# A change to a kernel

A Trainium2 kernel in Tile. Each change is traced through the code before it is run; then its result is given, and at the end why.

## The inputs

From the reference program:

~~~python
D_MODEL = 1024
BATCH = 1
SEQ = 256
DEPTH = 1
HEAD_DIM = 64
ROPE_DIM = HEAD_DIM // 4
ROPE_THETA = 500000.0
DIFF_HEADS = 4
DIFF_V_DIM = 2 * HEAD_DIM
NSA_HEADS = 8
NSA_KV_HEADS = 2
NSA_GROUP = NSA_HEADS // NSA_KV_HEADS
N_BRANCH = 3
CMP_BLOCK = 32
CMP_STRIDE = 16
CMP_HIDDEN = 4 * HEAD_DIM
SEL_BLOCK = 64
SEL_TOP_N = 16
WINDOW = 512
D_FF = 2816
Q_BLOCK = 128
SEL_Q_CHUNK = 64
MIX_WIDTH = DIFF_HEADS * DIFF_V_DIM + NSA_HEADS * HEAD_DIM
IN_SIZES = (DIFF_HEADS * 2 * HEAD_DIM, DIFF_HEADS * 2 * HEAD_DIM, DIFF_HEADS * DIFF_V_DIM,
            NSA_HEADS * HEAD_DIM) + (NSA_KV_HEADS * HEAD_DIM,) * 6 + (NSA_HEADS * N_BRANCH,)
IN_WIDTH = sum(IN_SIZES)
EPS = 1e-6
NEG_INF = -1e30
FORCE_SCORE = 1e9
DEPTH_2 = 2
ATTN_HEADS = 16
ATTN_KV_HEADS = 4
ATTN_GROUP = ATTN_HEADS // ATTN_KV_HEADS
ATTN_HEAD_DIM = 64
ATTN_Q_DIM = ATTN_HEADS * ATTN_HEAD_DIM
ATTN_KV_DIM = ATTN_KV_HEADS * ATTN_HEAD_DIM
ATTN_IN_DIM = ATTN_Q_DIM + 2 * ATTN_KV_DIM
WINDOW_2 = 128
def setup_inputs(seed=0):
    out = dict(first_inputs(seed))
    for name, value in second_inputs(seed + 1).items():
        if name != "x":
            out[name + "_2"] = value
    return out
def setup_inputs(seed=0):
    import zlib
    import numpy as np
    out = dict(_drawn_inputs(seed))
    spreads = {}
    factors = {'lambda_k1': 8.0,
     'lambda_q2': 8.0,
     'cmp_pe_k': 8.0,
     'attn_q_gain_2': 7.648,
     'attn_k_gain_2': 8.0,
     'gdn_norm_2': 3.486,
     'ffn_conv_b_2': 5.572,
     'attn_sinks_2': 8.0}
    for name, (base, spread) in spreads.items():
        noise = np.random.default_rng([zlib.crc32(name.encode()), seed]).standard_normal(out[name].shape)
        drawn = base * np.exp(spread * noise) if base else spread * noise
        out[name] = jnp.asarray(drawn.astype(out[name].dtype))
    for name, factor in factors.items():
        out[name] = (out[name] * factor).astype(out[name].dtype)
    return out
~~~

## The kernel

This version passes the check below. Parts that the changes do not touch are left out, as marked.

~~~python
import numpy as np
from contextlib import ExitStack, nullcontext
import concourse.bass as bass
import concourse.tile as tile
from concourse import mybir
from concourse._compat import with_exitstack
F32 = mybir.dt.float32
BF16 = mybir.dt.bfloat16
F32R = mybir.dt.float32r
I32 = mybir.dt.int32
AF = mybir.ActivationFunctionType
OP = mybir.AluOpType
AX = mybir.AxisListType
PSUM = bass.MemoryType.PSUM
DRAM = bass.MemoryType.DRAM
LAG = 5
NRAW = 3
NBIG = 12
U = 1.3
LEAD = 8
ALT = 'tr', 'lin', 'xn'
CMP = 15.0, 3.0, 0.8
W2K = dict(ws=(4, 4), wp=(2, 2), wt=(2, 1), wa=(2, 1))
NORM = 8.0
EPS = 1e-6
HALVES = slice(0, 64), slice(64, 128)
DEC = "c0", 2.0
CHAIN = 0.85
FILL = "z1", "v0", "kq1", "oa", "z2", "v1", "z3"
ENG = dict(z1=2, v0=3, oa=3, z2=2, z3=2, v1=3)
PRI = dict()
MP = 0, 1
MAGIC = 1597463007.0
BIG = 1e30
INV_FREQ = [1.0, 0.1939227432012558, 0.03760603070259094, 0.007292664609849453,
            0.0014142135623842478, 0.00027424818836152554, 5.3182957344688475e-05,
            1.0313385246263351e-05]
def split_bits(v, bits):
    m, e = np.frexp(v)
    hi = np.ldexp(np.round(m * 2.0 ** bits), int(e) - bits)
    return float(hi), v - hi
def host_consts():
    p = np.arange(128)
    cols, at = [], {}
    def put(name, a):
        a = np.asarray(a, np.float32).reshape(128, -1)
        at[name] = (sum(c.shape[1] for c in cols), a.shape[1])
        cols.append(a)
    put("idn", np.eye(128))
    causal = np.where(p[None, :] <= p[:, None], 0.0, -BIG)
    put("mask", np.concatenate([np.zeros((128, 128)), np.where(p[None, :] > p[:, None], 0.0, -BIG), causal], 1))
# ... lines 52 to 65 left out
    for b in (16,):
        s, d = p[:, None], p[None, :]
        m = (s // (2 * b) == d // (2 * b)) & (s // b % 2 == 0) & (d // b % 2 == 1)
        put(f"lv{b}", np.where(m, -1.0, 0.0) + np.eye(128))
    put("tri", (p[:, None] <= p[None, :]))
    y = np.arange(2)[None, :, None]
    s = np.arange(16)[None, None, :]
# ... lines 73 to 75 left out
    put("mb", np.where(p[:, None] // 16 == np.arange(8)[None, :], 0.5, 0.0))
    return np.ascontiguousarray(np.concatenate(cols, 1)), at
class Kern:
    def __init__(self, ctx, tc, ins, at, out):
        self.tc, self.nc, self.i, self.out = tc, tc.nc, ins, out
        nc = self.nc
        def pool(n, b, **k):
            return ctx.enter_context(tc.tile_pool(name=n, bufs=b, **k))
        self.per = pool("per", 1)
        self.raw = pool("raw", NRAW)
        self.wk = pool("wk", 2)
        self.k = self.flip = 0
        self.turns = {}
        self.alt = False
        self.sm = pool("sm", 2)
        self.big = pool("big", NBIG)
        self.ps = pool("ps", 2, space=PSUM)
        self.dr = pool("dr", 1, space=DRAM)
        self.units, self.gains, self.pend = {}, {}, set()
        self.ahead = LAG
        self.turn = 0
        self.x = [self.per.tile([128, 1024], F32, name=f"x{t}") for t in range(2)]
        for t in range(2):
            nc.sync.dma_start(self.x[t], ins["x"][0, t * 128:t * 128 + 128, :])
        cst = self.per.tile([128, ins["consts"].shape[1]], F32, name="cst")
        nc.sync.dma_start(cst, ins["consts"])
        self.c = {n: cst[:, o:o + w] for n, (o, w) in at.items()}
        self.idn = self.c["idn"]
        self.xTh = self.per.tile([128, 8, 256], F32R, name="xTh")
        self.xTl = self.per.tile([128, 8, 256], F32R, name="xTl")
        self.r = [None, None]
        self.junk = self.per.tile([128, 512], BF16, name="junk")
    def slot(self, name, dt=F32):
        t = self.big.tile([128, 2048], dt, name=name, tag="big")
        if name != "u":
            self.nc.gpsimd.memset(t[:, 0:1].bitcast(F32), 0.0)
        return t
    def work(self, tag, *sh):
        k = self.side(tag)
        t = self.wk.tile([128, 512], F32, name=f"{tag}{k}", bufs=W2K[tag][k])
        if not sh:
            return t
        pat = " ".join("abcd"[:len(sh)])
        n = int(np.prod(sh))
        return t[:, :n].rearrange(f"p ({pat}) -> p {pat}", **dict(zip("abcd", sh))) if len(sh) > 1 else t[:, :n]
    def small(self, name, n, bufs=1, dt=F32):
        sh = [128, n] if isinstance(n, int) else [128, *n]
        return self.sm.tile(sh, dt, name=f"{name}_{self.k}", bufs=bufs)
    def mid(self, name, n=1024, bufs=1, dt=F32):
        return self.wk.tile([128, n], dt, name=f"{name}_{self.side(name)}", bufs=bufs)
    def on(self, k, gen):
        while True:
            was, self.k = self.k, k
            r = next(gen, None)
            self.k = was
            if r is None:
                return
            yield r
    def side(self, tag):
        if tag not in ALT or not self.alt:
            return self.k
        self.turns[tag] = self.turns.get(tag, 1) ^ 1
        return self.turns[tag]
    def bank(self, tag, k=None):
        q = self.ps.tile([128, 512], F32, name=f"{tag}{self.side(tag)}", bufs=2)
        return q if k is None else q.rearrange("p (k n) -> p k n", k=k)
    def unit(self, W, k0, nk, c0, ncol, rows=None, shared=False, eng=None):
        key = (W.tensor.name, W.offset, k0, c0)
        if shared:
            self.pend ^= {key}
        if key in self.units:
            return self.units[key]
        nc = self.nc
        n = nk * ncol
        raw = self.raw.tile([128, 1024], F32, name="raw")
        def v(t):
            return t[:, :n].rearrange("p (k c) -> p k c", c=ncol)
        if rows is None:
            nc.sync.dma_start(v(raw), W[k0 * 128:(k0 + nk) * 128, c0:c0 + ncol]
                              .rearrange("(k p) c -> p k c", p=128))
        else:
            for j, r in enumerate(rows):
                nc.sync.dma_start(raw[j * 64:j * 64 + 64, :ncol], W[r:r + 64, c0:c0 + ncol])
        u = self.slot("u", F32R)
        hi, lo = u[:, :1024], u[:, 1024:]
        with self.sooner("u"):
            nc.scalar.copy(hi[:, :n], raw[:, :n])
            (eng or nc.vector.tensor_tensor)(lo[:, :n], raw[:, :n], hi[:, :n], op=OP.subtract)
        self.units[key] = (v(hi), v(lo))
        return self.units[key]
    def sooner(self, what):
        n = PRI.get(what, 0)
        return self.tc.high_priority(n) if n else nullcontext()
    def pick(self, what):
        n = ENG.get(what, 0)
        v, g = self.nc.vector.tensor_tensor, self.nc.gpsimd.tensor_tensor
        def sub(lo, raw, hi, op):
            self.turn += 1
            (g if n and self.turn % n == 0 else v)(lo, raw, hi, op=op)
        return sub
    def gain(self, g):
        key = (g.tensor.name, g.offset)
        if key not in self.gains:
            t = self.wk.tile([128, 1024], F32, name="gb")
            self.nc.sync.dma_start(t, g[None, :].to_broadcast([128, 1024]))
            self.gains[key] = t
        return self.gains[key]
    def bcast_load(self, pool, name, src, n):
        t = pool.tile([128, n], F32, name=name)
        self.nc.sync.dma_start(t, src[None, :].to_broadcast([128, n]))
        return t
    def split(self, hi, lo, src, col=None):
        if col is None:
            self.nc.scalar.copy(hi, src)
            self.nc.vector.tensor_tensor(lo, src, hi, op=OP.subtract)
        else:
            self.nc.scalar.activation(hi, src, AF.Copy, scale=col)
            self.nc.vector.scalar_tensor_tensor(lo, src, col, hi, op0=OP.mult, op1=OP.subtract)
    def mm3(self, out, xh, xl, wh, wl, first, last):
        mm = self.nc.tensor.matmul
        mm(out, xh, wh, start=first, stop=False)
        mm(out, xh, wl, start=False, stop=False)
        mm(out, xl, wh, start=False, stop=last)
    def rsqrt1(self, s, inv, post, keep):
        g = self.nc.gpsimd
        c = post / inv ** 0.5
        y = self.small(keep, 1, 2)
        h, p = (self.small(f"r{n}", 1) for n in "hp")
        g.tensor_scalar(y.bitcast(I32), s.bitcast(I32), -0.5, MAGIC + np.log2(c) * 2.0 ** 23,
                        op0=OP.mult, op1=OP.add)
        g.tensor_scalar(h, s, -0.5 / c ** 2, None, op0=OP.mult)
        for _ in range(3):
            g.tensor_scalar(p, y, y[:, 0:1], h[:, 0:1], op0=OP.mult, op1=OP.mult)
            g.tensor_scalar(y, p, 1.5, y[:, 0:1], op0=OP.add, op1=OP.mult)
        return y
    def rsqrtn(self, ss, inv, eps, keep=None):
        g = self.nc.gpsimd
        n = ss.shape[1]
        a, p = (self.small(f"r{k}{n}", n) for k in "ap")
        y = self.small(keep, n, 2) if keep else self.small(f"ry{n}", n)
# ... lines 216 to 224 left out
    def rsqrtv(self, ss, eps):
        v = self.nc.vector
        a, y, p = (self.small(f"v{k}", ss.shape[1]) for k in "ayp")
        v.tensor_scalar(a, ss, eps, None, op0=OP.add)
        v.tensor_scalar(y.bitcast(I32), a.bitcast(I32), -0.5, MAGIC, op0=OP.mult, op1=OP.add)
        for _ in range(3):
            v.scalar_tensor_tensor(p, y, -0.5, y, op0=OP.mult, op1=OP.mult)
            v.tensor_tensor(p, p, a, op=OP.mult)
            v.scalar_tensor_tensor(y, p, 1.5, y, op0=OP.add, op1=OP.mult)
        return y
    def row_rsqrt(self, src, post=1.0, keep="ry"):
        nc = self.nc
        ss = [self.small(f"ss{h}", 1) for h in range(2)]
        junk = self.junk
        for h in range(2):
            nc.scalar.activation(junk, src[h], AF.Square, accum_out=ss[h])
        s = self.small("ss", 1)
        nc.gpsimd.tensor_scalar(s, ss[0], ss[1][:, 0:1], EPS * 1024.0, op0=OP.add, op1=OP.add)
        return self.rsqrt1(s, 1.0 / 1024.0, post, keep)
    def prenorm(self, t, g, late):
        nc = self.nc
        x, gb = self.x[t], self.gain(g)
# ... lines 247 to 260 left out
    def transposes(self, srcs):
        p, n = srcs[0].shape
        q = self.bank("tr")
        v = q[:n, :len(srcs) * p].rearrange("n (k p) -> n k p", p=p)
        for j, s in enumerate(srcs):
            self.nc.tensor.transpose(v[:, j, :], s, self.idn[:p, :p])
        return v
    def post_norm(self, t, q, g, scale):
        nc = self.nc
        gb = self.gain(g)
        y = self.mid("xn")
        r = self.row_rsqrt(q, scale)
        sl = [slice(0, 512), slice(512, 1024)]
        for h in range(2):
            nc.vector.tensor_tensor(y[:, sl[h]], q[h], gb[:, sl[h]], op=OP.mult)
        for h in range(2):
            nc.vector.scalar_tensor_tensor(self.x[t][:, sl[h]], y[:, sl[h]], r[:, 0:1],
                                           self.x[t][:, sl[h]], op0=OP.mult, op1=OP.add)
    def residual(self, t, q):
        for h in range(2):
            self.residual_half(t, h, q[h])
    def residual_half(self, t, h, q):
        xs = self.x[t][:, h * 512:h * 512 + 512]
        self.nc.vector.tensor_tensor(xs, q, xs, op=OP.add)
    def linA(self, t, W, c0, ncol, evac, eng=None):
        q = self.bank("lin")
        nk = 2 if ncol > 128 else 8
        for k0 in range(0, 8, nk):
            wh, wl = self.unit(W, k0, nk, c0, ncol, shared=True, eng=eng)
            for k in range(nk):
                kk = k0 + k
# ... lines 292 to 297 left out
    def linK(self, t, W, kts, hh, hl, fin, rows=None, k_off=0, eng=None):
        q = [self.bank("lin") for _ in range(2)]
        for n, k in enumerate(kts):
            wh, wl = self.unit(W, k + k_off, 1, 0, 1024, rows(k) if rows else None, shared=True, eng=eng)
            xh, xl = (z[k // 8][:, k % 8, t * 128:t * 128 + 128] for z in (hh, hl))
            for h in range(2):
                s = slice(h * 512, h * 512 + 512)
                self.mm3(q[h], xh, xl, wh[:, 0, s], wl[:, 0, s], n == 0, n == len(kts) - 1)
            if n == len(kts) - 1:
                fin(t, q)
            yield U
    def linH(self, t, W, kts, hh, hl, fin, rows):
        us = []
        for h in range(2):
            q = self.bank("lin")
            for n, k in enumerate(kts):
                if h == 0:
                    us.append(self.unit(W, k, 1, 0, 1024, rows(k), shared=True))
                xh, xl = (z[0][:, k, t * 128:t * 128 + 128] for z in (hh, hl))
                s = slice(h * 512, h * 512 + 512)
# ... lines 318 to 321 left out
    def linB(self, W, ct, eng=None):
        v = self.bank("lin", 2)
        mm = self.nc.tensor.matmul
        for k0 in (0, 4):
            wh, wl = self.unit(W, k0, 4, ct * 128, 256, eng=eng)
            for j in range(2):
                for k in range(4):
# ... lines 329 to 336 left out
    def conv(self, acc, g, taps, bias):
        nc, n = self.nc, len(taps)
        if bias is None:
            nc.scalar.activation(acc, g, AF.Copy, scale=taps[-1])
        else:
            nc.scalar.activation(acc, g, AF.Identity, bias=bias, scale=taps[-1])
        for d in range(1, n):
            nc.vector.scalar_tensor_tensor(acc[:, d:], g[:, :256 - d], taps[n - 1 - d], acc[:, d:],
                                           op0=OP.mult, op1=OP.add)
    def columns(self, name, rows):
        n = sum(r.shape[0] for r in rows)
        a = self.work("wa", 128)
        o = 0
        for r in rows:
            self.nc.sync.dma_start(a[o:o + r.shape[0], :], r)
            o += r.shape[0]
        q = self.transposes([a[:n, :]])
        c = self.per.tile([128, n], F32, name=name)
        self.nc.scalar.copy(c, q[:, 0, :])
        return c
    def ffn_setup(self):
        i = self.i
        self.fcv = [self.columns(f"cv{l}", [i["ffn_conv_2"][l].rearrange("k (c p) -> (k c) p", p=128),
                                            i["ffn_conv_b_2"][l].rearrange("(c p) -> c p", p=128),
                                            i["gdn_norm_2"]])
                    for l in range(2)]
        self.gnc = self.fcv[0][:, 96:97]
    def glu_lead(self, t, st):
        if "uT" not in st:
            st["uT"] = self.slot("uT").rearrange("p (k n) -> p k n", k=8)
        for c0 in range(0, LEAD * 128, 512):
            def evac(q, c0=c0):
                tmp = self.work("wa")
                self.nc.scalar.activation(tmp, q, AF.Copy, scale=self.r[t][:, 0:1])
                p = self.transposes([tmp[:, j * 128:j * 128 + 128] for j in range(4)])
                self.nc.scalar.copy(st["uT"][:, c0 // 128:c0 // 128 + 4, t * 128:t * 128 + 128], p)
            yield from self.linA(t, st["Wu"], c0, 512, evac)
    def rms_row(self):
        nc = self.nc
        p = self.bank("tr")
        for t in range(2):
            d = self.work("wa", 128)
            nc.gpsimd.tensor_scalar(d, self.idn, self.r[t][:, 0:1], None, op0=OP.mult)
            nc.tensor.matmul(p[:, t * 128:t * 128 + 128], self.c["tri"][:, 127:128].to_broadcast([128, 128]), d,
                             start=True, stop=True)
        row = self.wk.tile([128, 256], F32, name="rrow", bufs=1)
        nc.scalar.copy(row, p[:, 0:256])
        return row[:, None, :].to_broadcast([128, 2, 256])
    def glu_both(self, st):
        nc = self.nc
        row = self.rms_row()
        hh, hl = st["hh"], st["hl"] = [], []
        setups = st.get("setups", [])
        for c in range(0, st["FF"] // 128, 2):
            if setups and c >= 4:
                setups.pop(0)()
            if c % 8 == 0:
                for z, n in ((hh, "hh"), (hl, "hl")):
                    z.append(self.slot(n, F32R).rearrange("p (k n) -> p k n", k=8))
            self.flip ^= 1
            self.k = self.flip
            g = self.linB(st["Wg"], c)
            sg = self.work("ws", 2, 256)
            if "conv" in st:
                cv = self.fcv[st["conv"]]
# ... lines 402 to 410 left out
            if c >= LEAD:
                nc.gpsimd.tensor_tensor(sg, sg, row, op=OP.mult)
            u = st["uT"][:, c:c + 2, :] if c < LEAD else self.linB(st["Wu"], c)
            h = self.work("wp", 2, 256)
            nc.vector.tensor_tensor(h, sg, u, op=OP.mult)
            self.split(*(z[c // 8][:, c % 8:c % 8 + 2, :] for z in (hh, hl)), h)
            yield 4 * U if c < LEAD else 8 * U
    def glu(self, t, st):
        yield from self.glu_lead(t, st)
        yield lambda: self.glu_both(st)
        yield from self.linK(t, st["Wd"], range(st["FF"] // 128), st["hh"], st["hl"], st["fin"])
    def rope_tables(self, tabs, r):
        out = [self.small(f"rt{k}", 16) for k in range(2)]
        for o, z in zip(out, tabs):
            self.nc.gpsimd.tensor_scalar(o, z, r, None, op0=OP.mult)
        return out
    def rope(self, q, d, cos, sin):
        nc = self.nc
        sh = list(q.shape[:-1]) + [16]
        n = int(np.prod(sh[1:]))
        a = self.mid("ra", 128)[:, :n]
# ... lines 432 to 443 left out
    def mask(self, t, kind):
        m = self.c["mask"].rearrange("p (b n) -> p b n", n=128)
        return m[:, 2:3] if t == 0 else m[:, kind::2 - kind]
    def scores(self, lhs, rhs, nk):
        v = self.bank("tr")[:, :len(lhs) * nk].rearrange("p (h k) -> p h k", k=nk)
        for j, (a, b) in enumerate(zip(lhs, rhs)):
            self.nc.tensor.matmul(v[:, j, :], a, b, start=True, stop=True)
        return v
    def softmax(self, q, mask, scale=None, sink=None):
        nc = self.nc
        H, nk = q.shape[1:]
        s = self.work("ws", H, nk)
        mx, nm, rs, r = (self.small(n, 4, 4) for n in ("mx", "nm", "rs", "rr"))
# ... lines 457 to 475 left out
    def probsT(self, s):
        H, nk = s.shape[1:]
        nb = nk // 128
        p = self.transposes([s[:, h, b * 128:b * 128 + 128] for b in range(nb) for h in range(H)])
        o = self.work("wp", nb * H, 128)
        self.nc.any.tensor_copy(o, p)
        return o.rearrange("p (b h) n -> p b h n", b=nb)
    def pipelined(self, items, depth=2):
        q = []
        for start, finish in items:
            q.append((finish, start()))
            yield 1.5
            if len(q) >= depth:
                f, a = q.pop(0)
                f(a)
                yield 1.2
        for f, a in q:
            f(a)
            yield 1.2
    def kv_pair(self, qT, kT, v, on, mask, first, last, scale=(None, None), sink=(None, None),
                gate=(None, None)):
        nc = self.nc
        hg, nk = len(qT[0]), kT[0].shape[1]
        nb = nk // 128
        def start():
            q = [self.bank("tr")[:, :hg * nk].rearrange("p (h k) -> p h k", k=nk) for _ in range(2)]
            for j in range(hg):
                for g in range(2):
                    nc.tensor.matmul(q[g][:, j, :], qT[g][j], kT[g], start=True, stop=True)
            out = []
            for g in range(2):
                s, r = self.softmax(q[g], mask, scale[g], sink[g])
                if gate[g] is not None:
                    nc.vector.tensor_tensor(r[:, :hg], r[:, :hg], gate[g], op=OP.mult)
                out.append((s, r))
            return out
        def finish(a):
            pT = []
            for s, r in a:
                for j in range(hg):
                    nc.vector.tensor_scalar(s[:, j, :], s[:, j, :], r[:, j:j + 1], None, op0=OP.mult)
                pT.append(self.probsT(s))
            for kb in range(nb):
                for g in range(2):
                    nc.tensor.matmul(on(g), v[g][kb], pT[g][:, kb], start=(first and kb == 0),
                                     stop=(last and kb == nb - 1), skip_group_check=True)
        return start, finish
    def mix_setup(self):
        nc, i = self.nc, self.i
        l4 = self.work("wa", 4, 64)
        for j, n in enumerate(("lambda_q1", "lambda_k1", "lambda_q2", "lambda_k2")):
            nc.sync.dma_start(l4[:, j, :], i[n][0][None, :].to_broadcast([128, 64]))
        pr = self.work("wa", 2, 64)
        nc.vector.tensor_tensor(pr, l4[:, 0::2, :], l4[:, 1::2, :], op=OP.mult)
        sm = self.sm.tile([128, 2], F32, name="lsum")
        nc.vector.tensor_reduce(sm, pr, axis=AX.X, op=OP.add)
        nc.scalar.activation(sm, sm, AF.Exp)
        self.lam = self.per.tile([128, 1], F32, name="lam")
        nc.vector.tensor_scalar(self.lam, sm[:, 0:1], sm[:, 1:2], 0.8 - 0.6, op0=OP.subtract, op1=OP.add)
        self.subln = self.bcast_load(self.per, "subln", i["diff_subln"][0], 128)
        nc.vector.tensor_scalar(self.subln, self.subln, 0.8, None, op0=OP.mult)
        self.w2 = self.per.tile([128, 2, 2, 64], F32, name="w2")
        for j, n in enumerate(("cmp_k_w2", "cmp_v_w2")):
            nc.sync.dma_start(self.w2[:, j], i[n][0].rearrange("(k p) c -> p k c", p=128))
        self.pe = self.columns("pe", [i[n][0].rearrange("(k a) d -> k (a d)", a=2)
                                      for n in ("cmp_pe_k", "cmp_pe_v")])
    def split_slots(self, st):
        for n in ("mh", "ml"):
            st[n] = [self.slot(n, F32R).rearrange("p (k n) -> p k n", k=8)]
    def carve(self, tiles):
        tiles = list(tiles)
        o = 2048
        cur = None
        def take(*sh):
            nonlocal o, cur
            n = int(np.prod(sh))
            if o + n > 2048:
                cur, o = tiles.pop(0), 0
            v = cur[:, o:o + n]
            o += n
            return v.rearrange("p (a b) -> p a b", a=sh[0]) if len(sh) == 2 else v
        return take
    def mix_alloc(self, st):
        take = self.carve([self.slot(f"mx{k}") for k in range(3)])
        st["qdT"] = [take(4, 128) for _ in range(2)]
        st["kdT"] = take(4, 256)
        st["dv"] = [take(512) for _ in range(2)]
        st["nqT"] = [take(4, 128) for _ in range(2)]
        st["kT"] = [take(256) for _ in range(2)]
        st["v"] = [[take(128) for _ in range(2)] for _ in range(2)]
        st["gate"] = [take(8, 3) for _ in range(2)]
        st["vcB"] = take(8, 64)
        self.split_slots(st)
        st["kcvc"] = self.dr.tile([256, 256], F32, name="kcvc")
    def mixer(self, t, st):
# ... lines 571 to 573 left out
        W = i["w_in"][0]
# ... lines 575 to 577 left out
        rh = self.small("rh", 1)
        nc.gpsimd.tensor_scalar(rh, r, 0.5, None, op0=OP.mult)
        nk = 128 * (t + 1)
        mask = self.mask(t, 0)
        def heads(dst_of):
            def evac(q):
                d = self.work("wa")
                nc.scalar.activation(d, q, AF.Copy, scale=r)
                self.rope(q.rearrange("p (h d) -> p h d", d=64), d.rearrange("p (h d) -> p h d", d=64), cos, sin)
                p = self.transposes([d[:, j * 128:j * 128 + 128] for j in range(4)])
                nc.any.tensor_copy(dst_of, p)
            return evac
        def ev_dv(q):
            nc.scalar.activation(st["dv"][t], q, AF.Copy, scale=r)
        def ev_nq(q):
            d = self.work("wa")
            dv = d.rearrange("p (i g d) -> p g i d", i=4, g=2)
            qv = q.rearrange("p (g i d) -> p g i d", g=2, i=4)
            nc.scalar.activation(dv, qv, AF.Copy, scale=r)
            self.rope(qv, dv, cos, sin)
            p = self.transposes([d[:, j * 128:j * 128 + 128] for j in range(4)])
            nc.any.tensor_copy(st["nqT"][t], p)
        def kv_branch(q, b):
            d = self.mid("kr", 128, 2)
            nc.scalar.activation(d, q[:, 0:128], AF.Copy, scale=r)
            self.rope(q[:, 0:128].rearrange("p (h d) -> p h d", d=64), d.rearrange("p (h d) -> p h d", d=64), cos, sin)
            p = self.transposes([d])
            nc.any.tensor_copy(st["kT"][b][:, ts], p[:, 0, :])
            nc.scalar.activation(st["v"][b][t], q[:, 128:256], AF.Copy, scale=r)
        def ev_4(q):
            d = self.work("wa", 256)
            nc.scalar.activation(d, q[:, 0:256], AF.Copy, scale=r)
            nc.sync.dma_start(st["kcvc"][ts, :], d)
            kv_branch(q[:, 256:512], 0)
        def ev_5(q):
            kv_branch(q[:, 0:256], 1)
            g = st["gate"][t]
            nc.scalar.activation(g, q[:, 256:280].rearrange("p (h b) -> p h b", b=3), AF.Tanh, scale=rh[:, 0:1])
            nc.vector.tensor_scalar(g, g, 0.5, 0.5, op0=OP.mult, op1=OP.add)
        def rows(k):
            return None if k < 4 else (512 + (k - 4) * 64, 768 + (k - 4) * 64)
        def proj(*chunks):
            for c0, ev in chunks:
                yield from self.linA(t, W, c0, min(512, 2840 - c0), ev)
        def spare():
            if t == 1:
                yield CMP[0]
                yield from self.compress(st)
        yield from proj((2048, ev_4))
        yield from merge(spare(), self.mix_rest(t, st, proj, heads, ev_dv, ev_nq, ev_5, nk, mask, rows))
    def mix_rest(self, t, st, proj, heads, ev_dv, ev_nq, ev_5, nk, mask, rows):
        ts = slice(t * 128, t * 128 + 128)
        yield from proj((0, heads(st["qdT"][t])), (512, heads(st["kdT"][:, :, ts])), (1024, ev_dv))
        yield from merge(self.diff(t, st, nk, mask), proj((1536, ev_nq), (2560, ev_5)))
        out = self.linK(t, self.i["w_out"][0], range(8), st["mh"], st["ml"], st["fin"], rows)
        yield from self.nsa(t, st, nk, mask)
        yield from out
# ... lines 635 to 639 left out
            def start():
                pr = []
                for m in range(2):
                    rw = slice(m * 64, m * 64 + 64)
                    q = self.scores([st["qdT"][t][rw, h0 + j, :] for j in range(hg)],
                                    [st["kdT"][rw, h0 + j, :nk] for j in range(hg)], nk)
                    pr.append(self.softmax(q, mask))
                return pr
# ... lines 648 to 664 left out
        yield from self.pipelined([item(h0) for h0 in range(0, 4, hg)])
# ... lines 666 to 683 left out
        def on(h0):
            def get(g):
                if not box:
                    box.append(self.bank("lin"))
                return box[0][HALVES[g], h0 * 128:(h0 + hg) * 128]
            return get
        items = []
# ... lines 691 to 706 left out
    def compress(self, st):
# ... lines 708 to 725 left out
        for a, n in enumerate(("cmp_k_w1", "cmp_v_w1")):
            for k0 in range(0, 16, 4):
                raw = self.raw.tile([128, 1024], F32, name="raw")
# ... lines 729 to 754 left out
        kb = self.sm.tile([128, 32], F32, name="kcB", bufs=1)
# ... lines 756 to 793 left out
    def swa_setup(self):
# ... lines 795 to 798 left out
        self.nsink = self.per.tile([128, 16], F32, name="nsink")
        nc.vector.tensor_scalar(self.nsink, self.sink, -1.0, None, op0=OP.mult)
        pi = self.sm.tile([128, 2], I32, name="pos_i")
        nc.sync.dma_start(pi, i["positions_2"][0].rearrange("(t p) -> p t", p=128))
        pf = self.sm.tile([128, 2], F32, name="pos_f")
        nc.vector.tensor_copy(pf, pi)
        sh = [128, 2, 8]
        a, k = (self.sm.tile(sh, F32, name=n) for n in ("ang", "angk"))
# ... lines 807 to 816 left out
        hp = self.sm.tile([128, 1], F32, name="halfpi")
        nc.vector.memset(hp, float(np.pi / 2))
        ab = self.sm.tile(sh, F32, name="anga")
        nc.vector.scalar_tensor_tensor(ab, a, -1.0, a, op0=OP.mult, op1=OP.max)
        self.cs2 = self.per.tile([128, 2, 2, 16], F32, name="cs2")
# ... lines 822 to 824 left out
    def swa(self, t, st):
# ... lines 826 to 833 left out
        W = i["attn_w_in_2"][0]
        cos, sin = self.cs2[:, 0, t, :], self.cs2[:, 1, t, :]
        r = self.r[t][:, 0:1]
        def ev_q(ch):
            def evac(q):
# ... lines 839 to 847 left out
                rq = st["rq", t, ch] = self.rsqrtn(ss, 1.0, 64.0 * EPS, "rq")
                nc.gpsimd.tensor_scalar(rq, rq, r, None, op0=OP.mult)
                p = self.transposes([d[:, j * 128:j * 128 + 128] for j in range(4)])
                nc.any.tensor_copy(st["qT"][t][:, ch * 4:ch * 4 + 4, :], p)
            return evac
        def ev_kv(q):
# ... lines 854 to 863 left out
            rk = self.rsqrtn(ss, 1.0 / 64.0, EPS)
            nc.gpsimd.tensor_scalar(rk, rk, r, None, op0=OP.mult)
            nc.vector.tensor_tensor(dv, dv, rk[:, :, None].to_broadcast([128, 4, 64]), op=OP.mult)
            p = self.transposes([d[:, j * 128:j * 128 + 128] for j in range(2)])
            nc.any.tensor_copy(st["kT"][:, :, ts], p)
        def rows(k):
            p, j = divmod(k, 4)
            return ((8 * p + j) * 64, (8 * p + 4 + j) * 64)
# ... lines 872 to 878 left out
    def swa_heads(self, t, st, p):
# ... lines 880 to 883 left out
        def on(h0):
            def get(g):
                if not box:
                    box.append(self.bank("lin"))
                return box[0][HALVES[g], h0 * 128:(h0 + hg) * 128]
            return get
        items = []
        for h0 in range(0, 4, hg):
            items.append(self.kv_pair(
                [[st["qT"][t][r, p * 4 + h0 + j, :] for j in range(hg)] for r in HALVES],
                [st["kT"][r, p, :nk] for r in HALVES],
# ... lines 895 to 897 left out
                sink=[[z[:, kv * 4 + h0:kv * 4 + h0 + hg] for z in (self.sink, self.nsink)] for kv in (2 * p, 2 * p + 1)]))
        yield from self.pipelined(items)
        ts = slice(t * 128, t * 128 + 128)
        self.split(st["mh"][0][:, p * 4:p * 4 + 4, ts], st["ml"][0][:, p * 4:p * 4 + 4, ts],
                   box[0].rearrange("p (k n) -> p k n", n=128))
        yield 1.0
    def gdn_setup(self):
        nc, i = self.nc, self.i
        self.dtb = self.bcast_load(self.per, "dtb", i["gdn_dt_bias_2"][0], 16)
        self.nal = self.bcast_load(self.per, "nal", i["gdn_a_log_2"][0], 16)
        nc.scalar.activation(self.nal, self.nal, AF.Exp)
        nc.vector.tensor_scalar(self.nal, self.nal, -1.0, None, op0=OP.mult)
        self.gcv = self.columns("gcv", [i["gdn_conv_2"][0].rearrange("k (c p) -> (k c) p", p=128)])
    def gdn_alloc(self, st):
        st["gcD"] = [self.dr.tile([16, 128], F32, name=f"gcD{z}") for z in range(2)]
        st["beta"] = self.sm.tile([128, 2, 16], F32, name="beta", bufs=1)
        for n in ("gc", "ngc", "eg", "sc", "kq", "oh", "ol", "sz", "M", "Q"):
            st[n] = {}
    def gdn_slots(self, st, hf):
        for n in "MQ":
            st[n][hf] = self.slot(n).rearrange("p (h n) -> p h n", h=16)
    def gdn_ba(self, t, st, q):
        nc, g = self.nc, self.nc.gpsimd
        def sm(n):
            return self.small(n, 16)
        be = st["beta"][:, t]
        nc.scalar.activation(be, q[:, 0:16], AF.Tanh, scale=0.5)
        g.tensor_scalar(be, be, 0.5, 0.5, op0=OP.mult, op1=OP.add)
        xa, e, d, s, s2 = (sm(f"sp{k}") for k in range(5))
        nc.vector.tensor_tensor(xa, q[:, 16:32], self.dtb, op=OP.add)
        nc.vector.scalar_tensor_tensor(e, xa, -1.0, xa, op0=OP.mult, op1=OP.max)
        nc.scalar.activation(e, e, AF.Exp, scale=-1.0)
        g.tensor_scalar(xa, xa, 0.0, None, op0=OP.max)
        g.tensor_scalar(d, e, 2.0, None, op0=OP.add)
        nc.vector.reciprocal(d, d)
        g.tensor_tensor(s, e, d, op=OP.mult)
        g.tensor_tensor(s2, s, s, op=OP.mult)
        g.tensor_scalar(d, s2, 1.0 / 15.0, None, op0=OP.mult)
        for k in (13, 11, 9, 7, 5, 3):
            nc.vector.scalar_tensor_tensor(d, d, 1.0 / k, s2, op0=OP.add, op1=OP.mult)
        nc.vector.scalar_tensor_tensor(d, d, 1.0, s, op0=OP.add, op1=OP.mult)
        nc.vector.scalar_tensor_tensor(d, d, 2.0, xa, op0=OP.mult, op1=OP.add)
        gg = sm("gg")
        g.tensor_tensor(gg, d, self.nal, op=OP.mult)
        p = self.bank("tr")
        nc.tensor.matmul(p[:, 0:16], self.c["tri"], gg, start=True, stop=True)
        nc.tensor.matmul(p[:, 16:32], self.c["tri"][:, 127:128].to_broadcast([128, 128]), gg, start=True, stop=True)
        gc, ngc, eg = sm("gc"), sm("ngc"), sm("eg")
        nc.vector.tensor_copy(gc, p[:, 0:16])
        nc.vector.tensor_scalar(ngc, p[:, 0:16], -1.0, None, op0=OP.mult)
        if t == 0:
            nc.vector.tensor_tensor(eg, p[:, 16:32], gc, op=OP.subtract)
            nc.scalar.activation(eg, eg, AF.Exp)
        else:
            nc.scalar.activation(eg, gc, AF.Exp)
            st["neg"] = sm("neg")
            g.tensor_scalar(st["neg"], eg, -1.0, None, op0=OP.mult)
        tp = self.transposes([gc])
        gT = self.mid("kr", 128, 2)
        nc.scalar.copy(gT[:16, :], tp[:, 0, :])
        nc.sync.dma_start(st["gcD"][t], gT[:16, :])
        st["gc"][t], st["ngc"][t], st["eg"][t] = gc, ngc, eg
    def lin_z(self, t, st, ch):
        nc, hf = self.nc, ch // 2
        if hf not in st["sz"]:
            z = self.slot("sz")
            st["sz"][hf] = [z[:, :1024], z[:, 1024:]]
        d = st["sz"][hf][t][:, ch % 2 * 512:ch % 2 * 512 + 512]
        def evac(q):
            th = self.work("wa")
            nc.scalar.activation(th, q, AF.Tanh, scale=0.5)
            nc.vector.scalar_tensor_tensor(d, th, 1.0, q, op0=OP.add, op1=OP.mult)
        yield from self.linA(t, self.i["gdn_w_in_2"][0], 4096 + ch * 512, 512, evac, self.pick(f"z{ch}"))
    def gdn(self, t, st):
        i = self.i
        if "gcD" not in st:
            self.gdn_alloc(st)
        yield from self.linA(t, i["gdn_w_in_2"][0], 6144, 32, lambda q: self.gdn_ba(t, st, q))
        yield from self.lin_z(t, st, 0)
        yield lambda: self.gdn_both(st)
        self.gdn_gate(t, st, 1)
        yield from self.linK(t, i["gdn_w_out_2"][0], range(8), st["oh"][1], st["ol"][1], st["fin"], k_off=8)
    def gdn_conv_pair(self, ct, eng=None):
        nc, cv = self.nc, self.gcv
        self.flip ^= 1
        self.k = self.flip
        g = self.linB(self.i["gdn_w_in_2"][0], ct, eng)
        a = self.work("ws", 2, 256)
        for j in range(2):
            self.conv(a[:, j, :], g[:, j, :], [cv[:, k * 32 + ct + j:k * 32 + ct + j + 1] for k in range(4)], None)
        return a
    def gdn_kq(self, st, hf):
        nc = self.nc
        st["ss", hf] = ss = self.sm.tile([128, 2, 2, 4], F32, name="kqss", bufs=2)
# ... lines 992 to 1025 left out
        def core(hf):
            yield from self.gdn_keys(st, hf)
            yield from self.gdn_base(st, hf)
        def lag(g, t=4 * U):
            yield t
            yield from g
        def z(*chs):
            def tile_z(t):
                for ch in chs:
                    yield from self.lin_z(t, st, ch)
            return merge(self.on(0, tile_z(0)), self.on(1, lag(tile_z(1))))
        def then(*gs):
            for g in gs:
                yield from g
        def out_a():
            yield from merge(*(self.on(t, lag(g) if t else g) for t, g in enumerate(
                self.linK(t, i["gdn_w_out_2"][0], range(8), st["oh"][0], st["ol"][0], self.residual, eng=self.pick("oa"))
                for t in range(2))))
        def gate_a():
            for t in range(2):
                self.gdn_gate(t, st, 0)
                yield 4.0
        def decays(hf):
            self.gdn_slots(st, hf)
            for t in range(2):
                yield from self.gdn_decay(t, st, hf)
        def main(g):
            return self.on(0, g)
        def extra(g):
            return self.on(1, g)
        done = set()
        def after(flag, g):
            while flag not in done:
                yield 0.5
            yield from g
        def mark(flag, g):
            yield from g
            done.add(flag)
# ... lines 1064 to 1086 left out
    def gdn_keys(self, st, hf):
        nc, g = self.nc, self.nc.gpsimd
        kq = st["kq"][hf]
        M, Q = st["M"][hf], st["Q"][hf]
        st["kt"] = self.wk.tile([128, 4, 128], F32, name="kt", bufs=1)
# ... lines 1092 to 1129 left out
    def gdn_base(self, st, hf):
        nc = self.nc
        M = st["M"][hf]
# ... lines 1133 to 1153 left out
        T = tb.rearrange("p (i k) -> p i k", k=16)
# ... lines 1155 to 1170 left out
    def gdn_merges(self, st, hf):
# ... lines 1172 to 1176 left out
        R = [slice(32 * b, 32 * b + 32) for b in range(4)]
        def banks():
            return [self.bank("tr", 16) for _ in range(2)]
        Y = self.work("wp", 16, 32)
# ... lines 1181 to 1201 left out
        Y = self.work("wp", 16, 32)
# ... lines 1203 to 1219 left out
        for z in range(2):
# ... lines 1221 to 1227 left out
            Y = self.work("wp", 8, 64)
# ... lines 1229 to 1235 left out
    def gdn_apply(self, st, hf):
# ... lines 1237 to 1239 left out
        for t in range(2):
            ro, sc = ro_[t], st["sc"][t, hf]
            ts = slice(t * 128, t * 128 + 128)
            for q in range(2):
                hs = slice(q * 4, q * 4 + 4)
                X = X0[:, (t * 2 + q) * 4:(t * 2 + q) * 4 + 4, :]
                if t == 1:
                    p = self.bank("tr", 4)
                    for j in range(2):
                        nc.tensor.matmul(p[:, 2 * j:2 * j + 2, :], kq[:, q * 2 + j, ts],
                                         S1[:, q * 4 + 2 * j:q * 4 + 2 * j + 2, :], start=True, stop=True)
                    for j in range(4):
# ... lines 1252 to 1255 left out
                    for j in range(2):
                        nc.tensor.matmul(p[:, 2 * j:2 * j + 2, :], kq[:, 4 + q * 2 + j, ts],
                                         S1[:, q * 4 + 2 * j:q * 4 + 2 * j + 2, :], start=True, stop=True)
                    qs = self.work("wt", 4, 128)
# ... lines 1260 to 1264 left out
                for j in range(4):
                    nc.tensor.matmul(p[:, j, :], X[:, j, :], ro[:, q * 4 + j, :], start=True, stop=True)
                u = self.work("wp", 4, 128)
                nc.scalar.copy(u, p)
                if t == 0:
# ... lines 1270 to 1274 left out
                    for j in range(2):
                        nc.tensor.matmul(p[:, 2 * j:2 * j + 2, :], kt[:, q * 2 + j, :], ud[:, 2 * j:2 * j + 2, :],
                                         start=True, stop=True)
                    nc.scalar.copy(S1[:, hs, :], p)
                yield 2.0
                p = self.bank("tr", 4)
                for j in range(4):
                    nc.tensor.matmul(p[:, j, :], Q[:, t * 8 + q * 4 + j, :], u[:, j, :], start=True, stop=True)
                if t == 0:
                    nc.any.tensor_copy(ro[:, hs, :], p)
# ... lines 1285 to 1289 left out
            for h in range(8):
                nc.scalar.activation(junk[:, h % 4 * 128:h % 4 * 128 + 128], ro[:, h, :], AF.Square, accum_out=ss[:, h:h + 1])
            g = nc.gpsimd
            f = self.small("of", 8, 4)
            g.tensor_tensor(ss, ss, sc["q2"], op=OP.mult)
# ... lines 1295 to 1298 left out
    def gdn_gate(self, t, st, hf):
# ... lines 1300 to 1308 left out
        for q in range(2):
            p = self.transposes([ro[:, q * 4 + j, :] for j in range(4)])
            self.split(*(st[n][hf][0][:, q * 4:q * 4 + 4, ts] for n in ("oh", "ol")), p, self.gnc)
    def prog(self, t, stages):
        for st in stages:
            self.prenorm(t, st["pre"], st.get("late", True))
            yield NORM
            yield from st["run"](t, st)
        self.nc.sync.dma_start(self.out[0, t * 128:t * 128 + 128, :], self.x[t])
    def build(self, upto=99, first=0):
        i = self.i
        def post(g, scale):
            return lambda t, q: self.post_norm(t, q, g, scale)
        def swiglu(n):
            return dict(run=self.glu, pre=i[n + "_norm_pre"][0], Wg=i[n + "_w_gate"][0], Wu=i[n + "_w_up"][0],
                        Wd=i[n + "_w_down"][0], FF=2816, fin=post(i[n + "_norm_post"][0], 0.5))
        def cglu(l):
            up = i["ffn_w_up_2"][l]
            return dict(run=self.glu, pre=i["ffn_norm_2"][l], Wg=up[:, 0:3072], Wu=up[:, 3072:6144],
                        Wd=i["ffn_w_down_2"][l], FF=3072, fin=self.residual, conv=l)
        stages = [swiglu("ff1"),
                  dict(run=self.mixer, pre=i["mix_norm_pre"][0], fin=post(i["mix_norm_post"][0], 1.0)),
                  swiglu("ff2"),
                  dict(run=self.swa, pre=i["mixer_norm_2"][0], fin=self.residual),
                  cglu(0),
                  dict(run=self.gdn, late=False, pre=i["mixer_norm_2"][1], fin=self.residual),
                  cglu(1)][first:upto]
        stages[0]["setups"] = [self.mix_setup, self.swa_setup, self.ffn_setup, self.gdn_setup]
        if first:
            for f in stages[0].pop("setups"):
                f()
        drive(self.on(0, self.prog(0, stages)), self.on(1, self.prog(1, stages)), LAG * U, lambda: len(self.pend) <= self.ahead)
def merge(*gens):
    live = [[0.0, n, g] for n, g in enumerate(gens)]
    now = 0.0
    while live:
        s = min(live)
        r = next(s[2], None)
        if r is None:
            live.remove(s)
            new = min(live)[0] if live else s[0]
        else:
            s[0] += r
            new = min(live)[0]
        new = max(new, now)
        if new > now or r is not None:
            yield new - now
        now = new
def slow(gen, f):
    for r in gen:
        yield r * f
def drive(g0, g1, lag, room):
    gens, clock, at = (g0, g1), [0.0, lag], [None, None]
    while at != ["end", "end"]:
        free = [n for n in range(2) if at[n] is None]
        if not free:
            for _ in at[0]():
                pass
            clock, at = [0.0, lag], [None, None]
            continue
        n = min(free, key=lambda k: (clock[k], k))
        if len(free) == 2 and not room():
            n = 1
        r = next(gens[n], "end")
        if isinstance(r, (int, float)):
            clock[n] += r
        else:
            at[n] = r
@with_exitstack
def tile_two_blocks(ctx, tc, ins, at, out, upto=99, first=0):
    Kern(ctx, tc, ins, at, out).build(upto, first)
_INS = ['x', 'ff1_norm_pre', 'ff1_w_gate', 'ff1_w_up', 'ff1_w_down', 'ff1_norm_post', 'mix_norm_pre', 'w_in',
        'lambda_q1', 'lambda_k1', 'lambda_q2', 'lambda_k2', 'diff_subln', 'cmp_pe_k', 'cmp_k_w1', 'cmp_k_w2',
# ... lines 1382 to 1386 left out
def kernel(**inputs):
    import concourse.bacc as _bacc
    from concourse.bass_utils import run_bass_kernel_spmd as _run
    nc = _bacc.Bacc("TRN2", target_bir_lowering=False, num_devices=1)
    consts, at = host_consts()
    arrays, ins = {}, {}
    for name in _INS + ["consts"]:
        a = consts if name == "consts" else np.ascontiguousarray(inputs[name])
        arrays[f"in_{name}_dram"] = a
        ins[name] = nc.dram_tensor(f"in_{name}_dram", a.shape, mybir.dt.from_np(a.dtype), kind="ExternalInput").ap()
    out = nc.dram_tensor("out_0_dram", (1, 256, 1024), F32, kind="ExternalOutput").ap()
    with tile.TileContext(nc, schedule_with_timeline_sim=True) as tc:
        tile_two_blocks(tc, ins, at, out)
    r = _run(nc, [arrays], core_ids=[0])
    return r.results[0]["out_0_dram"]
~~~

## The check

Each version is built for the chip and then run in the instruction-level simulator with its race detector on. The run must end, and the outputs must be finite and agree with the reference within bounds. A version can fail by a data race, a semaphore race, a deadlock, NaN or inf, wrong values, a read of memory that it has not written, or a refusal by the build. The simulator fills memory that was never written with NaN and refuses most reads of bytes that still belong to an earlier tile. Tile gives a tile its slot at its first write; tiles of one tag take their slots in the order in which the code first writes them, while other ready work may be reordered; a deadlock over slots is found when the kernel is built. The race detector takes semaphore waits and drains, with what follows from them, as order. Queue order serves between TensorE's matmuls and transposes, except in the row-tile case below; on another engine it does not order a compute instruction's write after an earlier compute instruction's read, whatever the distance. It also counts as data races, when nothing orders them, two engines on one PSUM bank and 32-partition quadrant, reads included; two matmuls from different row tiles of one tiling mode into one bank and quadrant; and two Pool instructions in which different Q7 cores both read or both write the same 16 partitions, the cores being counted from each operand's start partition. A wait on an engine's compute instruction covers its earlier compute instructions. Most reads of SBUF or PSUM bytes last written under another tensor's name are refused, padding included.

## Change 1, to the kernel above

~~~diff
--- before.py
+++ after.py
@@ -95,16 +95,21 @@
         self.ahead = LAG
         self.turn = 0
         self.x = [self.per.tile([128, 1024], F32, name=f"x{t}") for t in range(2)]
-        for t in range(2):
-            nc.sync.dma_start(self.x[t], ins["x"][0, t * 128:t * 128 + 128, :])
-        cst = self.per.tile([128, ins["consts"].shape[1]], F32, name="cst")
-        nc.sync.dma_start(cst, ins["consts"])
-        self.c = {n: cst[:, o:o + w] for n, (o, w) in at.items()}
-        self.idn = self.c["idn"]
+        self.load_x(0)
+        self.idn = self.per.tile([128, 128], F32, name="idn")
+        nc.sync.dma_start(self.idn, ins["consts"][:, :128])
+        self.cst = self.per.tile([128, ins["consts"].shape[1] - 128], F32, name="cst")
+        self.c = {n: self.cst[:, o - 128:o - 128 + w] for n, (o, w) in at.items() if n != "idn"}
+        self.one = self.per.tile([128, 1], F32, name="one")
+        nc.gpsimd.memset(self.one, 1.0)
         self.xTh = self.per.tile([128, 8, 256], F32R, name="xTh")
         self.xTl = self.per.tile([128, 8, 256], F32R, name="xTl")
         self.r = [None, None]
         self.junk = self.per.tile([128, 512], BF16, name="junk")
+    def load_x(self, t):
+        self.nc.sync.dma_start(self.x[t], self.i["x"][0, t * 128:t * 128 + 128, :])
+    def const_setup(self):
+        self.nc.sync.dma_start(self.cst, self.i["consts"][:, 128:])
     def slot(self, name, dt=F32):
         t = self.big.tile([128, 2048], dt, name=name, tag="big")
         if name != "u":
@@ -377,7 +382,7 @@
         for t in range(2):
             d = self.work("wa", 128)
             nc.gpsimd.tensor_scalar(d, self.idn, self.r[t][:, 0:1], None, op0=OP.mult)
-            nc.tensor.matmul(p[:, t * 128:t * 128 + 128], self.c["tri"][:, 127:128].to_broadcast([128, 128]), d,
+            nc.tensor.matmul(p[:, t * 128:t * 128 + 128], self.one.to_broadcast([128, 128]), d,
                              start=True, stop=True)
         row = self.wk.tile([128, 256], F32, name="rrow", bufs=1)
         nc.scalar.copy(row, p[:, 0:256])
@@ -941,7 +946,7 @@
         g.tensor_tensor(gg, d, self.nal, op=OP.mult)
         p = self.bank("tr")
         nc.tensor.matmul(p[:, 0:16], self.c["tri"], gg, start=True, stop=True)
-        nc.tensor.matmul(p[:, 16:32], self.c["tri"][:, 127:128].to_broadcast([128, 128]), gg, start=True, stop=True)
+        nc.tensor.matmul(p[:, 16:32], self.one.to_broadcast([128, 128]), gg, start=True, stop=True)
         gc, ngc, eg = sm("gc"), sm("ngc"), sm("eg")
         nc.vector.tensor_copy(gc, p[:, 0:16])
         nc.vector.tensor_scalar(ngc, p[:, 0:16], -1.0, None, op0=OP.mult)
@@ -1333,10 +1338,14 @@
                   cglu(0),
                   dict(run=self.gdn, late=False, pre=i["mixer_norm_2"][1], fin=self.residual),
                   cglu(1)][first:upto]
-        stages[0]["setups"] = [self.mix_setup, self.swa_setup, self.ffn_setup, self.gdn_setup]
+        stages[0]["setups"] = [self.const_setup, self.mix_setup, self.swa_setup, self.ffn_setup, self.gdn_setup]
         if first:
             for f in stages[0].pop("setups"):
                 f()
+        self.gain(stages[0]["pre"])
+        if "Wu" in stages[0]:
+            self.unit(stages[0]["Wu"], 0, 2, 0, 512)
+        self.load_x(1)
         drive(self.on(0, self.prog(0, stages)), self.on(1, self.prog(1, stages)), LAG * U, lambda: len(self.pend) <= self.ahead)
 def merge(*gens):
     live = [[0.0, n, g] for n, g in enumerate(gens)]
~~~

### Trace

1. The diff, hunk by hunk.
- Hunk 1 (`__init__`): only `x0` is loaded here, through the new `load_x(0)`. `idn` becomes its own `per` tile [128,128], loaded from `consts[:, :128]`. `cst` shrinks by 128 columns and its DMA moves to the new `const_setup`. `self.c` drops `idn` and shifts offsets by 128. A new `per` tile `one` [128,1] is set to 1.0 by a GpSimd memset.
- Hunk 2 (`rms_row`): the stationary operand of the matmul into the `tr` bank becomes `self.one.to_broadcast([128, 128])`.
- Hunk 3 (`gdn_ba`): the same replacement for the matmul into `p[:, 16:32]`.
- Hunk 4 (`build`): `const_setup` heads the setups list. Before `drive` come `gain(pre)` (tag `gb`), an unshared `unit(Wu, 0, 2, 0, 512)` (tags `raw`, `big`) and `load_x(1)`.

2. Offsets. `put("idn", np.eye(128))` is the first `put`, so `at["idn"] = (0, 128)` and `consts[:, :128]` is the identity. `mask` has o = 128, w = 384 and maps to `cst[:, 0:384]`; `const_setup` copies `consts[:, 128:]` to `cst` column 0 onward, so source column o lands at o − 128. The last constant, `mb`, ends at total − 128, which is the width of `cst`. Does anything still look up `self.c["idn"]`, now absent? The printed uses (`transposes`, `rms_row`) read `self.idn`. Bodies left out cannot be checked; the printed lookups are `mask` and `tri`.

3. Value of `one`. `tri` is `p[:, None] <= p[None, :]`, so column 127 is p ≤ 127, which is 1.0 on all 128 partitions. `one` holds the same column. Both are fp32 [128,1] SBUF patterns broadcast with step 0 along the free dimension, so partition dim 0 still steps one row and the matmul computes ones.T @ d: the column sums of diag(r), that is r along the row. In `gdn_ba` it gives the total of `gg` over 128 tokens. The numbers are unchanged.

4. The memset of `one`. GpSimd writes SBUF, a legal target. It is written in `__init__`, ahead of every read under the name `one`, so the TensorE reads get a read-after-write wait from Tile. Its neighbours on GpSimd: nothing before it; after it the `slot` memsets `t[:, 0:1]` and the `rsqrt1` chain. All of these start at partition 0 with 128 partitions, so core k keeps partitions 16k to 16k+15 in each, and they touch other tiles. No two Q7 cores meet on the same 16 partitions.

5. When is `cst` written? `glu_both` pops one setup per trip once `c >= 4`. FF = 2816 gives `range(0, 22, 2)`: c = 0 and 2 pop nothing, c = 4 runs `const_setup`, c = 6 `mix_setup`, c = 8 `swa_setup`, c = 10 `ffn_setup`, c = 12 `gdn_setup`, and c = 14 to 20 find the list empty. All five run; nine trips are available.

6. Is `cst` read before c = 4 of the first `glu_both`? The code traced before that point is `prenorm` for both t, `glu_lead` (`linA`, `transposes`), `rms_row`, and trips c = 0 and 2. `transposes` reads `self.idn`. `rms_row` was the printed reader of `tri` at that point, and hunk 2 removes that read: without it the matmul would have read an unwritten `cst`. The printed part of trips 0 and 2 uses `linB`, `work`, `split` and `st["uT"]`. `mix_setup`, at c = 6, comes after the load and reads `idn` through `columns`. `mask` is first read in `mixer`, `tri` in `gdn_ba`, both stages later in trace order, so the DMA precedes them and Tile draws the edge. The bodies of `prenorm`, `linA`, `linB` and lines 402 to 410 of `glu_both` are left out.

7. `load_x(1)`. `x1` is written before `drive`, and `prog(1)` is a generator whose `prenorm(1, ...)` is traced only inside `drive`. The write comes first in trace order. `load_x` uses `self.nc` and `self.i`, set on the first line of `__init__`.

8. Early `gain`. The key is `(g.tensor.name, g.offset)` of `stages[0]["pre"]`, the object that `prog` later hands to `prenorm`, whose `self.gain(g)` returns the cached tile. The `gb` tag has 2 slots; the order of first writes stays ff1 pre, ff1 post, mix pre and so on, with the same count. The first tile takes a free slot, so nothing waits.

9. Early `unit`: does the key match the later call? `glu_lead` calls `linA(t, Wu, 0, 512, evac)`; ncol = 512 > 128 gives nk = 2, and the first trip calls `unit(W, 0, 2, 0, 512, shared=True, eng=None)`. The key `(name, offset, 0, 0)` is the prefetched key, with n = 1024 and views [128, 2, 512] in both. `eng` is None in both, so the subtract stays on VectorE.

10. Does the unshared call upset `pend`? The prefetch skips `self.pend ^= {key}`. In `unit` the toggle stands above `if key in self.units: return`, so t = 0 adds the key and t = 1 removes it even on a cache hit. `room()` sees the same sizes, and `drive` interleaves as before. `linB` on `Wu` starts at c = `LEAD` = 8, c0 = 1024, a different key.

11. Order in the `big` tag (12 slots). Before: `uT` (memset in `glu_lead`), then u(0,0), u(2,0) and onward. After: u(0,0), `uT`, u(2,0). The first two tiles swap, both into an empty pool. Can a later tile wait for a slot that never frees? The set of tiles alive at each later point of the trace is unchanged: u(0,0) is still released after the `linA` matmuls of t = 1, `uT` after trip c = 6. No added tile, so the peak does not rise. `raw` (3 slots) keeps its order; its first tile is read by the ScalarE copy, which depends on that DMA alone, and by the VectorE subtract.

12. Queue neighbours of the moved instructions. Sync: x0, idn, gb, raw, x1, all into fresh slots with no waits. ScalarE: the `hi` copy now precedes the `prenorm` work in trace order and waits only on the raw DMA; VectorE's `lo` waits on that copy, a dependency within one tile `u`. The `cst` DMA at c = 4 goes to a `per` tile with its own slot, so it waits for no slot. No wait is removed: the one DMA became two, each with its own readers.

13. Space. `idn` plus `cst` hold the same columns as the old `cst`; `one` adds 4 bytes per partition. Padding adds at most a small amount per new tile. The total cannot be formed, since several allocations are left out.

14. Weighing. No printed line gives a race, a slot cycle or a changed value. The riskiest new access is a read of `cst` ahead of its late DMA; the one printed early reader is closed by `self.one.to_broadcast([128, 128])` in `rms_row`, and `const_setup` at the head of the setups list precedes the other setups and all later stages. What remains is an early use of `self.c` or a tight SBUF total in lines left out. The forecast is that the version passes.

Verdict before the run: it passes the check (chance of passing: 90 in 100).

### Result

The version deadlocked.

~~~text
DeadlockException: Deadlock detected!
Tile wa1_548 (needed by I-549, InstTensorTensor from kernel.py::534) is waiting for a slot of tag 'wa1' (without tag= or offset=, a tile's tag is its name) of pool 'wk' (bufs=1); all of that tag's slots are held by wa1_543.
Tile gb_5331 (needed by I-5332, InstDMACopy from kernel.py::185) is waiting for a slot of tag 'gb' (without tag= or offset=, a tile's tag is its name) of pool 'wk' (bufs=2); all of that tag's slots are held by gb_3496, gb_3526.
Tile u_2214 (needed by I-2215, InstTensorCopy from kernel.py::167) is waiting for a slot of tag 'big' of pool 'big' (bufs=12); all of that tag's slots are held by mh_2088, ml_2090, mx0_2082, mx1_2084, mx2_2086, u_2102, u_2113, u_2124, u_2135, u_2162, u_2173, u_2197.
Tile raw_2294 (needed by I-2295, InstDMACopy from kernel.py::159) is waiting for a slot of tag 'raw' (without tag= or offset=, a tile's tag is its name) of pool 'raw' (bufs=3); all of that tag's slots are held by raw_2212, raw_2244, raw_2276.
If the tiles on a line above must be live at the same time, raise bufs= for their tag or give some of them another tag.
  line 1407, in kernel: with tile.TileContext(nc, schedule_with_timeline_sim=True) as tc:
~~~

## Trying a fix

The first line says that `wa1_548`, needed by the TensorTensor I-549, waits for the one slot of `wa1`, held by `wa1_543`. In `mix_setup` those are `pr` and `l4`: the multiply writes `pr` while reading `l4`, so two slots are needed. `W2K` gives `wa` two slots for k = 0 and one for k = 1. `self.k` follows `self.flip`, which is 1 after trip c = 0, 0 after c = 2 and 1 after c = 4. `mix_setup` ran at c = 4 under k = 0; heading the list with `const_setup` moved it to c = 6 under k = 1. The waits on `gb`, `big` and `raw` are likely consequences. A repair must return every setup to its old trip: starting the pops at c = 2 does so, since `const_setup` takes no work tile. A second `wa1` slot would cost SBUF and leave the other setups shifted.

~~~diff
--- before.py
+++ after.py
@@ -394,5 +394,5 @@
         setups = st.get("setups", [])
         for c in range(0, st["FF"] // 128, 2):
-            if setups and c >= 4:
+            if setups and c >= 2:
                 setups.pop(0)()
             if c % 8 == 0:
~~~

`const_setup` now runs at c = 2 and only issues a DMA into a `per` tile. `mix_setup` returns to c = 4 under `wa0` with two slots, and the remaining setups regain their former sides. No tile or slot is added. The message came when the context closed, so the lookups in `self.c` held. What remains is a left-out read of `cst` before c = 2, or a fault of the early unit and loads that the deadlock hid; both look unlikely. Chance of passing: 90 in 100.

The patched version passed the check.

The pass confirms that returning the setups to their old trips removes the deadlock, and that the other waits needed no repair; the patched version was not run on a chip. The patch cures the fault for the check and adds no ordering edge by itself. It gives up one trip of the deferral of the `cst` load. `mix_setup` still depends on the parity. The try's sentence that a repair must return every setup to its old trip is too strict: the first line of the message asks only that `mix_setup` find two slots of its `wa` tag.

## Why change 1 failed

A tile can never get a slot when every slot of its tag is held by a tile that still has to be read by the new tile's first write, or by an instruction that waits for that write. `mix_setup` keeps `l4` and `pr` live together in one `tensor_tensor`, and `wa=(2, 1)` offers two slots on side 0 alone. Before the change only the trip protected these lines: the pop at c = 4 stands above `self.flip ^= 1` and so still saw k = 0.

On a chip. The build stops while the instructions are being ordered, so no program exists and nothing reaches a chip.

The trace in hindsight. Step 5 ran the right loop but followed only the list: "c = 4 runs `const_setup`, c = 6 `mix_setup`". It assumed that a setup behaves the same on any trip, and did not carry `self.flip` and `self.k` along. Step 6 then placed `mix_setup` "at c = 6" and checked only its read of `idn`. No step visited the `wa` tag, although steps 8 and 11 counted slots for `gb`, `big` and `raw`. Step 14 is false where it says that no printed line gives a slot cycle, and where it leaves only an early use of `self.c` or a tight SBUF total as risks.

Everything needed was printed: the pop above `self.k = self.flip`, `work` naming its tile `f"{tag}{k}"` with `bufs=W2K[tag][k]`, and the two `work("wa", ...)` calls in `mix_setup`. The counts in steps 2, 5 and 9 hold; the prefetches of steps 7 to 11 stand in the patched version.

To carry over. When a change shifts the loop trip on which a deferred function runs, carry along the loop's alternating state that selects tag names and `bufs`. Then count, for that side, the tiles of one tag that must be live at the same time, whether for one instruction or for several that depend on each other, against the slots.
